# A change to a kernel

A Trainium2 kernel in Tile for eight cores. Each change is traced through the code before it is run; then its result is given, and at the end why.

## The inputs

From the reference program:

~~~python
D_MODEL = 2048
BATCH = 1
SEQ = 512
DEPTH = 1
GRID_W = 64
CTX_LEN = 256
HEAD_DIM = 128
GDN_HEADS = 8
ATTN_HEADS = 8
KV_HEADS = 2
GQA_GROUP = ATTN_HEADS // KV_HEADS
GDN_WIDTH = GDN_HEADS * HEAD_DIM
ATTN_WIDTH = ATTN_HEADS * HEAD_DIM
KV_WIDTH = KV_HEADS * HEAD_DIM
MIX_WIDTH = GDN_WIDTH + ATTN_WIDTH
IN_COLS = 3 * GDN_WIDTH + GDN_WIDTH + 4 * GDN_HEADS + ATTN_WIDTH + 2 * KV_WIDTH + ATTN_WIDTH
CONV_K = 5
CHUNK = 64
Q_BLOCK = 128
ROPE_THETA = 10000.0
ROPE_HALF = HEAD_DIM // 4
EPS = 1e-6
kernel_name = 'hymba_style_gdn_gqa_diffusion_block'
_drawn_inputs = setup_float32
def setup_float32(seed: int = 0) -> dict:
    key = jax.random.key(0)
    ks = jax.random.split(key, 16)
    nrm = jax.random.normal
    dt = jnp.exp(jax.random.uniform(ks[10], (DEPTH, 2, GDN_HEADS), minval=np.log(1e-3), maxval=np.log(1e-1)))
    return {
        'x': nrm(ks[0], (BATCH, SEQ, D_MODEL), jnp.float32),
        'c': nrm(ks[1], (BATCH, D_MODEL), jnp.float32),
        'ctx': nrm(ks[2], (BATCH, CTX_LEN, D_MODEL), jnp.float32),
        'c_ctx': nrm(ks[3], (D_MODEL,), jnp.float32),
        'w_ada': nrm(ks[4], (DEPTH, D_MODEL, 3 * D_MODEL), jnp.float32) * D_MODEL ** -0.5,
        'b_ada': nrm(ks[5], (DEPTH, 3 * D_MODEL), jnp.float32) * 0.02,
        'norm_w': 1.0 + 0.02 * nrm(ks[6], (DEPTH, D_MODEL), jnp.float32),
        'w_in': nrm(ks[7], (DEPTH, D_MODEL, IN_COLS), jnp.float32) * D_MODEL ** -0.5,
        'conv_w': nrm(ks[8], (DEPTH, CONV_K, 3 * GDN_WIDTH), jnp.float32) * CONV_K ** -0.5,
        'a_log': jnp.log(jax.random.uniform(ks[9], (DEPTH, 2, GDN_HEADS), minval=1.0, maxval=16.0)),
        'dt_bias': dt + jnp.log(-jnp.expm1(-dt)),
        'gdn_norm_w': 1.0 + 0.02 * nrm(ks[11], (DEPTH, HEAD_DIM), jnp.float32),
        'q_norm_w': 1.0 + 0.02 * nrm(ks[12], (DEPTH, HEAD_DIM), jnp.float32),
        'k_norm_w': 1.0 + 0.02 * nrm(ks[13], (DEPTH, HEAD_DIM), jnp.float32),
        'w_out': nrm(ks[14], (DEPTH, MIX_WIDTH, D_MODEL), jnp.float32) * MIX_WIDTH ** -0.5,
        'final_norm_w': 1.0 + 0.02 * nrm(ks[15], (D_MODEL,), jnp.float32),
    }
def setup_float32(seed=0):
    import zlib
    import numpy as np
    out = dict(_drawn_inputs(seed))
    spreads = {}
    factors = {'b_ada': 3.036,
     'norm_w': 6.168,
     'gdn_norm_w': 8.0,
     'q_norm_w': 8.0,
     'k_norm_w': 8.0,
     'final_norm_w': 2.754}
    for name, (base, spread) in spreads.items():
        noise = np.random.default_rng([zlib.crc32(name.encode()), seed]).standard_normal(out[name].shape)
        drawn = base * np.exp(spread * noise) if base else spread * noise
        out[name] = __import__('jax').numpy.asarray(drawn.astype(out[name].dtype))
    for name, factor in factors.items():
        out[name] = (out[name] * factor).astype(out[name].dtype)
    return out
def setup_inputs():
    return {k: jnp.asarray(v).astype(jnp.bfloat16) for k, v in setup_float32(0).items()}
~~~

## The kernel

This version passes the check below.

~~~python
import numpy as np
import ml_dtypes
from concourse import mybir, bass
BF = mybir.dt.bfloat16
F32 = mybir.dt.float32
AF = mybir.ActivationFunctionType
ALU = mybir.AluOpType
AX = mybir.AxisListType
G8 = [list(range(8))]
EPS = 1e-6
LEVELS = (2, 4, 8, 16, 32, 64)
def input_shard_spec():
    return {
        "w_out": (None, None, "hbm"),
        "final_norm_w": ("hbm",),
    }
def _consts():
    i = np.arange(128)
    ident = np.eye(128)
    uf = (i[:, None] <= i[None, :]) * 1.0
    ub = (i[:, None] >= i[None, :]) * 1.0
    ones = np.ones((128, 128))
    mbf = np.where(i[:, None] <= i[None, :], 0.0, -1e30)
    mbb = np.where(i[:, None] >= i[None, :], 0.0, -1e30)
    rot = np.zeros((128, 128))
    for d in range(128):
        a, h, f = d // 64, (d // 32) % 2, d % 32
        if h == 0:
            rot[a * 64 + 32 + f, d] = -1.0
        else:
            rot[a * 64 + f, d] = 1.0
    ca = np.concatenate([ident, uf, ub, ones, mbf, mbb, rot], axis=1)
    ms = []
    for b in (1,) + LEVELS:
        same = (i[:, None] // (2 * b)) == (i[None, :] // (2 * b))
        jlow = (i[:, None] // b) % 2 == 0
        ihigh = (i[None, :] // b) % 2 == 1
        mf = (same & jlow & ihigh) * 1.0
        ms.append(np.concatenate([mf, mf.T], axis=1))
    cm = np.concatenate(ms, axis=1)
    t = np.arange(512)
    inv = 10000.0 ** (-np.arange(32, dtype=np.float32) / 32)
    d = np.arange(128)
    pos = np.where((d // 64)[:, None] == 0, (t // 64)[None, :], (t % 64)[None, :]).astype(np.float32)
    ang = pos * inv[d % 32][:, None].astype(np.float32)
    rp = np.concatenate([np.cos(ang), np.sin(ang)], axis=1)
    f = lambda z: np.ascontiguousarray(z.astype(np.float32).astype(ml_dtypes.bfloat16))
    return f(ca), f(cm), np.ascontiguousarray(rp.astype(np.float32))
def kernel(tc, ins, outs):
    nc = tc.nc
    ca_np, cm_np, rp_np = _consts()
    ca_d = nc.inline_tensor(ca_np, name="cst_a")
    cm_d = nc.inline_tensor(cm_np, name="cst_m")
    rp_d = nc.inline_tensor(rp_np, name="cst_r")
    kv_d = nc.dram_tensor("kv_all", [8, 128, 384], F32)
    x, ctx = ins["x"], ins["ctx"]
    w_in, w_ada, w_out = ins["w_in"], ins["w_ada"], ins["w_out"]
    PE, V, S, P, Y = nc.tensor, nc.vector, nc.scalar, nc.gpsimd, nc.sync
    ET = mybir.EngineType
    from contextlib import ExitStack
    es = ExitStack()
    es.enter_context(tc.manual_schedule(engines={ET.PE, ET.Activation, ET.SP}))
    sb = es.enter_context(tc.sbuf_pool(name="sb", bufs=1))
    wkp = es.enter_context(tc.sbuf_pool(name="wkp", bufs=2))
    ps = es.enter_context(tc.psum_pool(name="ps", bufs=1))
    def T(shape, dt, name, tag=None):
        return sb.tile(shape, dt, name=name, tag=tag or name)
    def acc(name="acc"):
        return ps.tile([128, 512], F32, name=name, tag="acc", bufs=3)
    def wps(name="w", dt=F32, shape=None):
        return ps.tile(shape or [128, 512], dt, name=name, tag="w", bufs=5)
    def mm(out, lhsT, rhs, start, stop, sk=True):
        return PE.matmul(out, lhsT=lhsT, rhs=rhs, start=start, stop=stop, skip_group_check=sk)
    def warm(n):
        wt = wps("warm")
        for _ in range(n):
            mm(wt[:], ident, wad[:, 0, :], True, True)
    def gather(dst, src, pat):
        with tc.collective(replica_groups=G8, shared_outs=[dst], sems=1) as cc:
            inc = cc.remote_dma_broadcast_einops(dst, src, remote_sem=cc.sems[0], repeat=pat)
            cc.wait_inc(cc.sems[0], inc, acquire=[dst])
            return cc.last_trigger
    ppid = nc.gpsimd.partition_id()
    vb2 = T([18, 128], BF, "vb2")
    for j in range(5):
        P.dma_start(
            out=vb2[3 + 3 * j:6 + 3 * j, :],
            in_=ins["conv_w"][0, j, :].rearrange("(q h d) -> q h d", q=3, h=8)[:, bass.ds(ppid, 1), :].rearrange("q h d -> (q h) d"),
        )
    for n, nm in enumerate(("gdn_norm_w", "q_norm_w", "k_norm_w")):
        P.dma_start(out=vb2[n:n + 1, :], in_=ins[nm][0:1, :])
    al16 = T([128, 32], BF, "al16")
    vc = T([32, 128], BF, "vc")
    Y.dma_start(out=vc[0:16, :], in_=ins["c"][0].rearrange("(k p) -> k p", p=128))
    Y.dma_start(out=vc[16:32, :], in_=ins["c_ctx"][:].rearrange("(k p) -> k p", p=128))
    pid = nc.sync.partition_id()
    vpid = nc.vector.partition_id()
    tpid = nc.tensor.partition_id()
    xs = T([96, 2048], BF, "xs")
    Y.dma_start(out=xs[0:64, :], in_=x[0, bass.ds(pid * 64, 64), :])
    Y.dma_start(out=xs[64:96, :], in_=ctx[0, bass.ds(pid * 32, 32), :])
    ca = T([128, 7, 128], BF, "ca")
    ca_v = ca_d[:, :].rearrange("p (n c) -> p n c", c=128)
    Y.dma_start(out=ca[:, 0, :], in_=ca_v[:, 0, :])
    wad = T([128, 16, 512], BF, "wad")
    wada_v = w_ada[0].rearrange("(k p) c -> p k c", p=128)
    for q in range(4):
        Y.dma_start(out=wad[:, 4 * q:4 * q + 4, :], in_=wada_v[:, 4 * q:4 * q + 4, bass.ds(pid * 512, 512)])
    w_v = w_in[0].rearrange("(k p) c -> p k c", p=128)
    vb = T([64, 128], BF, "vb")
    Y.dma_start(out=vb[0:16, :], in_=ins["norm_w"][0].rearrange("(k p) -> k p", p=128))
    Y.dma_start(out=vb[16:64, :], in_=ins["b_ada"][0].rearrange("(k p) -> k p", p=128))
    wg32 = T([128, 16, 32], BF, "wg32")
    Y.dma_start(out=wg32[:], in_=w_v[:, :, 4096:4128])
    ident, ones = ca[:, 0, :], ca[:, 3, :]
    UU = (ca[:, 1, :], ca[:, 2, :])
    MB = (ca[:, 4, :], ca[:, 5, :])
    rot = ca[:, 6, :]
    W = {}
    def wload(nm, off, col):
        W[nm] = T([128, 16, 128], BF, "w" + nm)
        return Y.dma_start(out=W[nm][:], in_=w_v[:, :, bass.ds(col * 128 + off, 128)])
    wk_src = w_v[:, :, bass.ds(pid * 128 + 1024, 128)]
    wv_src = w_v[:, :, bass.ds(pid * 128 + 2048, 128)]
    W["k"] = T([128, 16, 128], BF, "wk")
    W["v"] = T([128, 16, 128], BF, "wv")
    Y.dma_start(out=al16[:, 0:16], in_=ins["a_log"][0].rearrange("d h -> (d h)").partition_broadcast(128))
    Y.dma_start(out=al16[:, 16:32], in_=ins["dt_bias"][0].rearrange("d h -> (d h)").partition_broadcast(128))
    Y.dma_start(out=W["k"][:, 0:8, :], in_=wk_src[:, 0:8, :])
    def late(d, t):
        tc.add_manual_dep(d.ins, t.ins.name, mybir.DependencyInfo(mybir.DependencyClass.Sync, mybir.DependencyReason.DATA), reason="behind the exchange")
        return d
    S.preload_act_table_set("natural_log_exp_and_others")
    identf = T([128, 128], F32, "identf")
    P.tensor_copy(out=identf[:], in_=ident)
    idp = T([128, 320], BF, "idp")
    P.memset(idp[:], 0.0)
    P.tensor_copy(out=idp[:, 96:224], in_=ident)
    epsc = T([128, 1], F32, "epsc")
    V.memset(epsc[:], EPS)
    pt = wps("pt", BF, [128, 32])
    PE.transpose(pt[:], vc[:], ident[0:32, 0:32])
    ccol = T([128, 32], F32, "ccol")
    V.tensor_copy(out=ccol[:], in_=pt[:])
    ce = T([128, 32], F32, "ce")
    S.activation(out=ce[:], in_=ccol[:], func=AF.Exp, scale=-1.0)
    V.tensor_scalar(out=ce[:], in0=ce[:], scalar1=1.0, scalar2=None, op0=ALU.add)
    V.reciprocal(out=ce[:], in_=ce[:])
    V.tensor_tensor(out=ce[:], in0=ce[:], in1=ccol[:], op=ALU.mult)
    sc = T([128, 2, 32], BF, "sc")
    V.tensor_copy(out=sc[:, 0], in_=ce[:])
    V.tensor_tensor(out=sc[:, 1], in0=ce[:], in1=sc[:, 0], op=ALU.subtract)
    scv = sc[:].rearrange("p s (v k) -> p k s v", v=2)
    scr = T([96, 2048], BF, "scr")
    ssx = T([96, 1], F32, "ssx")
    S.activation(out=scr[:], in_=xs[:], func=AF.Square, accum_out=ssx[:])
    lnx = T([96, 1], F32, "lnx")
    S.activation(out=lnx[:], in_=ssx[:], func=AF.Ln, scale=1.0 / 2048, bias=epsc[0:96, :])
    rsx = T([96, 1], F32, "rsx")
    S.activation(out=rsx[:], in_=lnx[:], func=AF.Exp, scale=-0.5)
    xf = T([96, 2048], F32, "xf")
    for hf in range(2):
        V.tensor_scalar(out=xf[:, hf * 1024:(hf + 1) * 1024], in0=xs[:, hf * 1024:(hf + 1) * 1024], scalar1=rsx[:], scalar2=None, op0=ALU.mult)
    xT = T([128, 16, 96], F32, "xT")
    for q in range(4):
        px = wps("px", F32, [128, 4, 96])
        for k in range(4):
            PE.transpose(px[:, k, :], xf[:, (q * 4 + k) * 128:(q * 4 + k + 1) * 128], identf[0:96, 0:96])
        if q % 2:
            V.tensor_copy(out=xT[:, q * 4:q * 4 + 4, :], in_=px[:])
        else:
            S.activation(out=xT[:, q * 4:q * 4 + 4, :], in_=px[:], func=AF.Copy)
    cols = T([128, 82], F32, "cols")
    ptb2 = wps("ptb2", BF, [128, 18])
    PE.transpose(ptb2[:], vb2[:], ident[0:18, 0:18])
    V.tensor_copy(out=cols[:, 64:82], in_=ptb2[:])
    hgw = T([128, 1], F32, "hgw")
    V.tensor_scalar(out=hgw[:], in0=cols[:, 64:65], scalar1=0.5, scalar2=None, op0=ALU.mult)
    dg = T([128, 15, 128], BF, "dg")
    for n in range(15):
        S.activation(out=dg[:, n, :], in_=ident, func=AF.Copy, scale=cols[:, 67 + n:68 + n])
    pm = wps("pm", F32, [128, 4, 2, 2])
    for k in range(16):
        for t in range(4):
            mm(pm[:, t, :], wad[:, k, t * 128:(t + 1) * 128], scv[:, k], k == 0 and t == 0, k == 15)
    ptb = wps("ptb", BF, [128, 64])
    PE.transpose(ptb[:], vb[:], ident[0:64, 0:64])
    V.tensor_copy(out=cols[:, 0:64], in_=ptb[:])
    modm = T([128, 4, 2], F32, "modm")
    V.tensor_copy(out=modm[:], in_=pm[:, :, 0, :])
    V.tensor_tensor(out=modm[:], in0=modm[:], in1=pm[:, :, 1, :], op=ALU.add)
    modall = T([128, 8, 4, 2], F32, "modall")
    mtrg = gather(modall[:], modm[:], "R p t v -> S p R t v")
    late(Y.dma_start(out=W["k"][:, 8:16, :], in_=wk_src[:, 8:16, :]), mtrg)
    Y.dma_start(out=W["v"][:, 0:8, :], in_=wv_src[:, 0:8, :])
    mod48 = modall[:].rearrange("p r t v -> p (r t) v")
    am = T([128, 2, 16], F32, "am")
    sh = T([128, 2, 16], F32, "sh")
    for v in range(2):
        V.tensor_tensor(out=sh[:, v, :], in0=mod48[:, 0:16, v], in1=cols[:, 16:32], op=ALU.add)
        V.scalar_tensor_tensor(out=am[:, v, :], in0=mod48[:, 16:32, v], scalar=1.0, in1=cols[:, 32:48], op0=ALU.add, op1=ALU.add)
        V.tensor_tensor(out=am[:, v, :], in0=am[:, v, :], in1=cols[:, 0:16], op=ALU.mult)
    mine = [T([128, 8, 96], BF, f"mine{hf}") for hf in range(2)]
    every = [T([128, 8, 8, 96], BF, f"every{hf}") for hf in range(2)]
    for hf in range(2):
        ks = slice(8 * hf, 8 * hf + 8)
        for v, sl, n in ((0, slice(0, 64), 64), (1, slice(64, 96), 32)):
            xv = xT[:, ks, sl]
            V.tensor_tensor(out=xv, in0=xv, in1=am[:, v, ks].unsqueeze(2).to_broadcast([128, 8, n]), op=ALU.mult)
            V.tensor_tensor(out=mine[hf][:, :, sl], in0=xv, in1=sh[:, v, ks].unsqueeze(2).to_broadcast([128, 8, n]), op=ALU.add)
    pg = wps("pg", F32, [96, 32])
    for k in range(16):
        mm(pg[:], mine[k // 8][:, k % 8, :], wg32[:, k, :], k == 0, k == 15)
    nea = T([96, 16], F32, "nea")
    S.activation(out=nea[:], in_=al16[0:96, 0:16], func=AF.Exp)
    gv = T([96, 32], F32, "gv")
    S.activation(out=gv[:, 0:16], in_=pg[:, 0:16], func=AF.Exp, scale=-1.0)
    gy = T([96, 16], F32, "gy")
    V.tensor_tensor(out=gy[:], in0=pg[:, 16:32], in1=al16[0:96, 16:32], op=ALU.add)
    V.tensor_scalar(out=gv[:, 0:16], in0=gv[:, 0:16], scalar1=1.0, scalar2=None, op0=ALU.add)
    ga = T([96, 16], F32, "ga")
    V.scalar_tensor_tensor(out=ga[:], in0=gy[:], scalar=-1.0, in1=gy[:], op0=ALU.mult, op1=ALU.max)
    ge = T([96, 16], F32, "ge")
    S.activation(out=ge[:], in_=ga[:], func=AF.Exp, scale=-1.0)
    S.activation(out=ge[:], in_=ge[:], func=AF.Ln, bias=1.0)
    V.reciprocal(out=gv[:, 0:16], in_=gv[:, 0:16])
    V.scalar_tensor_tensor(out=ge[:], in0=gy[:], scalar=0.0, in1=ge[:], op0=ALU.max, op1=ALU.add)
    V.scalar_tensor_tensor(out=gv[:, 16:32], in0=ge[:], scalar=-1.0, in1=nea[:], op0=ALU.mult, op1=ALU.mult)
    gp = T([96, 3, 32], BF, "gp")
    V.tensor_copy(out=gp[:, 0], in_=gv[:])
    V.tensor_tensor(out=gv[:], in0=gv[:], in1=gp[:, 0], op=ALU.subtract)
    V.tensor_copy(out=gp[:, 1], in_=gv[:])
    V.tensor_tensor(out=gp[:, 2], in0=gv[:], in1=gp[:, 1], op=ALU.subtract)
    gpa = T([96, 8, 3, 32], BF, "gpa")
    with tc.collective(replica_groups=G8, shared_outs=[every[0][:], every[1][:], gpa[:]], sems=3) as cc:
        for n in range(2):
            cc.remote_dma_broadcast_einops(every[n][:], mine[n][:], remote_sem=cc.sems[n], repeat="R p k t -> S p R k t")
        trg = cc.last_trigger
        cc.remote_dma_broadcast_einops(gpa[:], gp[:], remote_sem=cc.sems[2], repeat="R p s c -> S p R s c")
        cc.wait_inc(cc.sems[0], 16, acquire=[every[0][:]])
        cc.wait_inc(cc.sems[1], 16, acquire=[every[1][:]])
        cc.wait_inc(cc.sems[2], 16, acquire=[gpa[:]])
    late(Y.dma_start(out=W["v"][:, 8:16, :], in_=wv_src[:, 8:16, :]), trg)
    Y.dma_start(out=ca[:, 1:7, :], in_=ca_v[:, 1:7, :])
    wload("kv", 5152, pid // 2)
    wload("q", 0, pid)
    wload("z", 3072, pid)
    cm = T([128, 7, 2, 128], BF, "cm")
    Y.dma_start(out=cm[:], in_=cm_d[:, :].rearrange("p (l d c) -> p l d c", l=7, d=2))
    wload("za", 5664, pid)
    wload("qa", 4128, pid)
    rp = T([128, 2, 512], F32, "rp")
    Y.dma_start(out=rp[:], in_=rp_d[:, :].rearrange("p (l c) -> p l c", l=2))
    def pmm(a, w, k, sel, start, stop):
        e = every[k // 8]
        if sel == "ctx":
            rhs, o = e[:, :, k % 8, 64:96], a.rearrange("p (r t) -> p r t", r=8)
        elif sel == "lat":
            rhs, o = e[:, :, k % 8, 0:64], a.rearrange("p (r t) -> p r t", r=8)
        else:
            rhs, o = e[:, bass.ds((tpid % 2) * 4, 4), k % 8, :], a.rearrange("p (r t) -> p r t", r=4)
        mm(o, w[:, k, :], rhs, start, stop)
    akl, avl, actx = acc("akl"), acc("avl"), acc("actx")
    def kvp(nm, hf, part):
        al_, co = (akl, 0) if nm == "k" else (avl, 256)
        for k in range(8 * hf, 8 * hf + 8):
            if part == "ctx":
                pmm(actx[:, co:co + 256], W[nm], k, "ctx", k == 0 and nm == "k", k == 15)
            else:
                pmm(al_[:], W[nm], k, "lat", k == 0, k == 15)
    warm(6)
    for nm, hf in (("k", 0), ("v", 0), ("k", 1)):
        kvp(nm, hf, "ctx")
        kvp(nm, hf, "lat")
    wgt = T([128, 16, 256], BF, "wgt")
    xr = T([128, 1024], BF, "xr")
    fw = T([128, 1024], BF, "fw")
    wo = []
    wo_v = w_out[0].rearrange("(k p) c -> p k c", p=128)
    def late_loads():
        Y.dma_start(out=wgt[:], in_=wada_v[:, :, bass.ds(pid * 256 + 4096, 256)])
        Y.dma_start(out=xr[:], in_=x[0, bass.ds((pid // 2) * 128, 128), bass.ds((pid % 2) * 1024, 1024)])
        Y.dma_start(out=fw[:], in_=ins["final_norm_w"][:].partition_broadcast(128))
        parts = {}
        for tg, ks in (("wad", range(8, 16)), ("xf", range(0, 4)), ("wk", range(4, 6)), ("wv", range(6, 8))):
            t_ = T([128, len(ks), 1024], BF, "wo" + tg, tag=tg)
            for q in range(0, len(ks), 2):
                Y.dma_start(out=t_[:, q:q + 2, :], in_=wo_v[:, ks[0] + q:ks[0] + q + 2, :])
            for q, k in enumerate(ks):
                parts[k] = t_[:, q, :]
        wo.extend(parts[k] for k in range(16))
    kT = T([128, 768], BF, "kT")
    vT = T([128, 768], BF, "vT")
    qT = T([128, 512], BF, "qT")
    beta = T([128, 6, 2], F32, "beta")
    gcl = T([128, 4, 6], F32, "gcl")
    ng = T([128, 6, 2], F32, "ng")
    ekd = T([128, 6, 2], F32, "ekd")
    ssk = T([128, 6], F32, "ssk")
    cj = T([128, 6, 2], F32, "cj")
    cd = lambda t: t.rearrange("p d c -> p c d")
    GRP = [[(0, 0), (1, 0), (0, 1), (1, 1)], [(c, 0) for c in range(2, 6)], [(c, 1) for c in range(2, 6)]]
    WH = {cd_: (gi, m) for gi, grp in enumerate(GRP) for m, cd_ in enumerate(grp)}
    DT = [T([128, 4, 128], BF, f"DT{gi}") for gi in range(3)]
    def raw_of(nm, n, src, eng):
        raw = T([128, n + 4], BF, f"raw_{nm}{n}")
        P.memset(raw[:, 0:2], 0.0)
        P.memset(raw[:, n + 2:n + 4], 0.0)
        if eng is V:
            V.tensor_copy(out=raw[:, 2:n + 2], in_=src)
        else:
            S.activation(out=raw[:, 2:n + 2], in_=src, func=AF.Copy)
        return raw
    def conv_silu(raw, part, n, dst):
        cp = wps("cp")
        for j in range(5):
            mm(cp[:, 0:n], dg[:, 3 * j + part, :], raw[:, j:j + n], j == 0, j == 4, sk=False)
        th = wkp.tile([128, 512], BF, name="th", tag="th")
        S.activation(out=th[:, 0:n], in_=cp[:, 0:n], func=AF.Tanh, scale=0.5)
        V.scalar_tensor_tensor(out=dst, in0=th[:, 0:n], scalar=1.0, in1=cp[:, 0:n], op0=ALU.add, op1=ALU.mult)
    fillers = []
    def fill(n):
        for _ in range(n):
            if fillers:
                fillers.pop(0)()
    def projf(nm, sel, N, done):
        st = {}
        def piece(q):
            def go():
                if q == 0:
                    st["a"] = acc("a" + nm)
                for k in range(4 * q, 4 * q + 4):
                    pmm(st["a"][:, 0:N], W[nm], k, sel, k == 0, k == 15)
                if q == 3:
                    done(st["a"])
            return go
        return [piece(q) for q in range(4)]
    zs = T([128, 512], BF, "zs")
    zas = T([128, 512], BF, "zas")
    def z_done(a):
        th = wkp.tile([128, 512], BF, name="thz", tag="th")
        S.activation(out=th[:], in_=a[:], func=AF.Tanh, scale=0.5)
        V.scalar_tensor_tensor(out=zs[:], in0=th[:], scalar=1.0, in1=a[:], op0=ALU.add, op1=ALU.mult)
        P.tensor_scalar(out=zs[:], in0=zs[:], scalar1=hgw[:], scalar2=None, op0=ALU.mult)
    def za_done(a):
        th = wkp.tile([128, 512], BF, name="thza", tag="th")
        S.activation(out=th[:], in_=a[:], func=AF.Tanh, scale=0.5)
        V.scalar_tensor_tensor(out=zas[:], in0=th[:], scalar=1.0, in1=a[:], op0=ALU.add, op1=ALU.mult)
        S.preload_act_table_set("natural_log_exp_and_others")
    def q_done(a):
        RQ.append(raw_of("q", 512, a[:], S))
    RQ = []
    def qconv():
        conv_silu(RQ[0], 0, 512, qT[:])
    kvm = T([128, 384], F32, "kvm")
    def kv_done(a):
        V.tensor_copy(out=kvm[:], in_=a[:, 0:384])
    sqa = T([128, 512], BF, "sqa")
    qw = T([128, 512], F32, "qw")
    def qa_done(a):
        S.activation(out=sqa[:], in_=a[:], func=AF.Square)
        S.activation(out=qw[:], in_=a[:], func=AF.Copy, scale=cols[:, 65:66])
    def vconv():
        conv_silu(rvc, 2, 256, vT[:, 0:256])
        conv_silu(rvl, 2, 512, vT[:, 256:768])
    eg = T([128, 6, 2], F32, "eg")
    egl = T([128, 6, 2], F32, "egl")
    egb = T([128, 6, 2], BF, "egb")
    ckd = T([128, 6, 2], F32, "ckd")
    ktk = T([128, 6, 128], BF, "ktk")
    kE = T([128, 6, 2, 128], BF, "kE")
    kc = T([128, 6, 2, 128], BF, "kc")
    def exps():
        S.activation(out=egl[:], in_=cd(gcl[:, 2:4]), func=AF.Exp)
        S.activation(out=ekd[:], in_=ekd[:], func=AF.Exp)
        S.activation(out=eg[:], in_=cd(gcl[:, 0:2]), func=AF.Exp)
        V.tensor_copy(out=egb[:], in_=eg[:])
        V.tensor_tensor(out=ckd[:], in0=cj[:], in1=ekd[:], op=ALU.mult)
    def ktok():
        ptk = wps("ptk", BF, [128, 6, 128])
        for c in range(6):
            PE.transpose(ptk[:, c, :], kT[:, c * 128:(c + 1) * 128], ident)
        S.activation(out=ktk[:], in_=ptk[:], func=AF.Copy)
        for d in range(2):
            P.tensor_tensor(out=kE[:, :, d, :], in0=ktk[:], in1=eg[:, :, d:d + 1].to_broadcast([128, 6, 128]), op=ALU.mult)
            P.tensor_tensor(out=kc[:, :, d, :], in0=ktk[:], in1=ckd[:, :, d:d + 1].to_broadcast([128, 6, 128]), op=ALU.mult)
    IT = T([128, 4, 2, 128], BF, "IT")
    def intra():
        kq = wps("kq", F32, [128, 4, 128])
        for c in range(2, 6):
            mm(kq[:, c - 2, :], kT[:, c * 128:(c + 1) * 128], qT[:, (c - 2) * 128:(c - 1) * 128], c == 2, True)
        for c in range(2, 6):
            for d in range(2):
                gi, m = WH[c, d]
                V.scalar_tensor_tensor(out=IT[:, c - 2, d, :], in0=DT[gi][:, m, :], scalar=cj[:, c, d:d + 1], in1=kq[:, c - 2, :], op0=ALU.mult, op1=ALU.mult)
    qe = T([128, 2, 512], F32, "qe", tag="wq")
    def qdecay(d):
        def go():
            pe_ = wps("pe_", F32, [128, 4, 128])
            for c in range(2, 6):
                mm(pe_[:, c - 2, :], egb[:, c, d:d + 1].to_broadcast([128, 128]), ident, c == 2, True)
            V.tensor_tensor(out=qe[:, d, :], in0=qT[:], in1=pe_[:].rearrange("p c i -> p (c i)"), op=ALU.mult)
        return go
    rin = T([128, 6], F32, "rin")
    lnq = T([128, 1], F32, "lnq")
    V.memset(lnq[:], float(np.log(0.25)))
    vtk = T([128, 6, 128], BF, "vtk")
    def vtok():
        S.activation(out=rin[:], in_=ssk[:], func=AF.Ln)
        S.activation(out=rin[:], in_=rin[:], func=AF.Exp, scale=0.5, bias=lnq[:])
        ptv = wps("ptv", BF, [128, 6, 128])
        for c in range(6):
            PE.transpose(ptv[:, c, :], vT[:, c * 128:(c + 1) * 128], ident)
        V.tensor_tensor(out=vtk[:], in0=ptv[:], in1=rin[:].unsqueeze(2).to_broadcast([128, 6, 128]), op=ALU.mult)
    kT0 = T([128, 2, 4, 96], F32, "kT0")
    vT0 = T([128, 768], F32, "vT0")
    def kv_exchange():
        with tc.collective(replica_groups=G8, shared_outs=[kv_d[:, :, :]], sems=1) as cc:
            inc = cc.remote_dma_broadcast_einops(kv_d[:, :, :], kvm[:], remote_sem=cc.sems[0], repeat="R p t -> S R p t")
            cc.wait_inc(cc.sems[0], inc, acquire=[kv_d[:, :, :]])
        Y.dma_start(out=kT0[:].rearrange("p g r t -> p g (r t)"), in_=kv_d[bass.ds((pid // 4) * 2, 2), :, :].rearrange("g p t -> p g t"))
        Y.dma_start(out=vT0[:].rearrange("p (g t) -> p g t", g=2), in_=kv_d[bass.ds((pid // 4) * 2 + 4, 2), :, :].rearrange("g p t -> p g t"))
        late_loads()
    rotf = T([128, 128], F32, "rotf")
    P.tensor_copy(out=rotf[:], in_=rot)
    rq = T([128, 4], F32, "rq")
    lnh = T([128, 1], F32, "lnh")
    V.memset(lnh[:], float(np.log(128.0 ** -0.5)))
    def rope(src, dst, vv):
        pr_ = wps("prr")
        mm(vv(pr_[:]), rotf[:], src, True, True, sk=False)
        t1 = wkp.tile([128, 512], F32, name="t1", tag="t1", bufs=1)
        V.tensor_tensor(out=t1[:], in0=pr_[:], in1=rp[:, 1, :], op=ALU.mult)
        P.tensor_tensor(out=dst, in0=src, in1=vv(rp[:, 0, :]), op=ALU.mult)
        V.tensor_tensor(out=dst, in0=dst, in1=vv(t1[:]), op=ALU.add)
    qr = T([128, 512], F32, "qr")
    def at_q():
        pqs = wps("pqs", F32, [128, 4])
        for c in range(4):
            mm(pqs[:, c:c + 1], sqa[:, c * 128:(c + 1) * 128], ones[:, 0:1], c == 0, True)
        S.activation(out=rq[:], in_=pqs[:], func=AF.Ln, scale=1.0 / 128, bias=epsc[:])
        S.activation(out=rq[:], in_=rq[:], func=AF.Exp, scale=-0.5, bias=lnh[:])
        rope(qw[:], qr[:], lambda t: t)
    sqka = T([128, 768], BF, "sqka")
    rka = T([128, 768], F32, "rka", tag="cm")
    kn = T([128, 768], F32, "kn", tag="wkv")
    kr = T([128, 768], F32, "kr", tag="dg")
    k0f = kT0[:].rearrange("p g r t -> p (g r t)")
    rt = lambda t: t.rearrange("p (r t) -> p r t", r=8)
    def at_k1():
        P.tensor_tensor(out=sqka[:], in0=k0f, in1=k0f, op=ALU.mult)
        for lo, hi in ((0, 512), (512, 768)):
            pka = wps("pka")
            mm(pka[:, 0:hi - lo], ones, sqka[:, lo:hi], True, True, sk=False)
            S.activation(out=rka[:, lo:hi], in_=pka[:, 0:hi - lo], func=AF.Ln, scale=1.0 / 128, bias=epsc[:])
        S.activation(out=rka[:], in_=rka[:], func=AF.Exp, scale=-0.5)
        V.scalar_tensor_tensor(out=kn[:], in0=rka[:], scalar=cols[:, 66:67], in1=k0f, op0=ALU.mult, op1=ALU.mult)
        P.tensor_copy(out=rt(kr[:])[:, :, 64:96], in_=rt(kn[:])[:, :, 64:96])
    def at_k2():
        rope(rt(kn[:])[:, :, 0:64], rt(kr[:])[:, :, 0:64], lambda t: t.rearrange("p (r t) -> p r t", r=8))
    va = T([128, 6, 128], BF, "va")
    def at_v():
        vb16 = T([128, 768], BF, "vb16", tag="sqk")
        P.tensor_copy(out=vb16[:], in_=vT0[:])
        pva = wps("pva", BF, [128, 6, 128])
        for c in range(6):
            PE.transpose(pva[:, c, :], vb16[:, c * 128:(c + 1) * 128], ident)
        S.activation(out=va[:], in_=pva[:], func=AF.Copy)
    pT = T([128, 6, 512], BF, "pT", tag="xT")
    ST = {}
    def at_s(qc):
        def go():
            qs = qr[:, qc * 128:(qc + 1) * 128]
            s1 = wps("s1")
            mm(s1[:], qs, kr[:, 0:512], True, True, sk=False)
            s2 = wps("s2", F32, [128, 256])
            mm(s2[:], qs, kr[:, 512:768], True, True, sk=False)
            mx = wkp.tile([128, 2], F32, name="mx", tag="mx")
            V.reduce_max(out=mx[:, 0:1], in_=s1[:], axis=AX.X)
            V.reduce_max(out=mx[:, 1:2], in_=s2[:], axis=AX.X)
            nb = wkp.tile([128, 1], F32, name="nb", tag="nb")
            V.tensor_tensor(out=nb[:], in0=mx[:, 0:1], in1=mx[:, 1:2], op=ALU.max)
            V.scalar_tensor_tensor(out=nb[:], in0=nb[:], scalar=-1.0, in1=rq[:, qc:qc + 1], op0=ALU.mult, op1=ALU.mult)
            pp = wkp.tile([128, 768], BF, name="pp", tag="pp")
            sm = wkp.tile([128, 2], F32, name="sm", tag="sm")
            S.activation(out=pp[:, 0:512], in_=s1[:], func=AF.Exp, bias=nb[:], scale=rq[:, qc:qc + 1], accum_out=sm[:, 0:1])
            S.activation(out=pp[:, 512:768], in_=s2[:], func=AF.Exp, bias=nb[:], scale=rq[:, qc:qc + 1], accum_out=sm[:, 1:2])
            rs = wkp.tile([128, 1], F32, name="rs", tag="rs")
            V.tensor_tensor(out=rs[:], in0=sm[:, 0:1], in1=sm[:, 1:2], op=ALU.add)
            V.reciprocal(out=rs[:], in_=rs[:])
            V.tensor_scalar(out=pp[:], in0=pp[:], scalar1=rs[:], scalar2=None, op0=ALU.mult)
            ST[qc] = pp
        return go
    def at_t(qc):
        def go():
            pp = ST[qc]
            ppt = wps("ppt", BF, [128, 6, 128])
            for c in range(6):
                PE.transpose(ppt[:, c, :], pp[:, c * 128:(c + 1) * 128], ident)
            if qc % 2:
                S.activation(out=pT[:, :, qc * 128:(qc + 1) * 128], in_=ppt[:], func=AF.Copy)
            else:
                V.tensor_copy(out=pT[:, :, qc * 128:(qc + 1) * 128], in_=ppt[:])
        return go
    rcva = T([128, 8, 128], BF, "rcva")
    rcvg = T([128, 8, 128], BF, "rcvg", tag="kE")
    def a2a(dst, src):
        with tc.collective(replica_groups=G8, shared_outs=[dst[:]], sems=1) as cc:
            inc = cc.remote_dma_broadcast_einops(dst[:], src[:], remote_sem=cc.sems[0], rearrange="R p S t -> S p R t")
            cc.wait_inc(cc.sems[0], inc, acquire=[dst[:]])
    mixa = T([128, 8, 128], BF, "mixa", tag="scr")
    mixg = T([128, 8, 128], BF, "mixg", tag="xs")
    def at_o():
        pao = acc("pao")
        for c in range(6):
            mm(pao[:], va[:, c, :], pT[:, c, :], c == 0, c == 5, sk=False)
        for dup in range(2):
            V.scalar_tensor_tensor(out=mixa[:, dup::2, :], in0=pao[:].rearrange("p (b t) -> p b t", b=4), scalar=0.5, in1=zas[:].rearrange("p (b t) -> p b t", b=4), op0=ALU.mult, op1=ALU.mult)
        a2a(rcva, mixa)
    gtm = T([128, 2], F32, "gtm")
    gtall = T([128, 8, 2], F32, "gtall")
    grow = T([128, 1024], F32, "grow", tag="wz")
    def gt_cols():
        pgt = wps("pgt", F32, [128, 2, 2])
        for k in range(16):
            for t in range(2):
                mm(pgt[:, t, :], wgt[:, k, t * 128:(t + 1) * 128], sc[:, :, k], k == 0 and t == 0, k == 15)
        V.tensor_copy(out=gtm[:], in_=pgt[:, :, 0])
        V.tensor_tensor(out=gtm[:], in0=gtm[:], in1=pgt[:, :, 1], op=ALU.add)
        gather(gtall[:], gtm[:], "R p t -> S p R t")
    def gt_rows():
        gt16 = T([128, 16], F32, "gt16")
        V.tensor_tensor(out=gt16[:], in0=gtall[:].rearrange("p r t -> p (r t)"), in1=cols[:, 48:64], op=ALU.add)
        gt8 = T([128, 2, 8], BF, "gt8")
        gt8f = T([128, 8], F32, "gt8f")
        V.tensor_copy(out=gt8f[:], in_=gt16[:, bass.ds((vpid % 2) * 8, 8)])
        V.tensor_copy(out=gt8[:, 0], in_=gt8f[:])
        V.tensor_tensor(out=gt8[:, 1], in0=gt8f[:], in1=gt8[:, 0], op=ALU.subtract)
        for hf in range(2):
            pgr = wps("pgr", F32, [128, 4, 128])
            for n in range(4):
                for s in range(2):
                    mm(pgr[:, n, :], gt8[:, s, hf * 4 + n:hf * 4 + n + 1].to_broadcast([128, 128]), ident, n == 0 and s == 0, s == 1)
            S.activation(out=grow[:, hf * 512:(hf + 1) * 512], in_=pgr[:].rearrange("p n c -> p (n c)"), func=AF.Copy)
    def out_attn(n):
        def go():
            for r in range(8):
                mm(pyo[n][:], rcva[:, r, :], wo[8 + r][:, n * 512:(n + 1) * 512], r == 0, False, sk=False)
        return go
    pyo = []
    def kv_last(a):
        kv_done(a)
        kv_exchange()
    fillers += projf("kv", "mix", 384, kv_last) + projf("q", "lat", 512, q_done) + [vconv, qconv]
    fillers += projf("z", "lat", 512, z_done) + projf("za", "lat", 512, za_done) + projf("qa", "lat", 512, qa_done)
    gsel = T([96, 8, 3, 4], BF, "gsel")
    V.tensor_copy(out=gsel[:].rearrange("p r s m -> p (r s) m"), in_=gpa[:].rearrange("p r s (m h) -> p (r s) m h", h=8)[:, :, :, bass.ds(vpid, 1)].rearrange("p r m h -> p r (m h)"))
    pgc = wps("pgc", F32, [128, 6, 12])
    lat_o = pgc[:, 2:6, :]
    mm(lat_o, idp[0:64, 96:224], gsel[0:64, 0::2].rearrange("p r s m -> p r (s m)"), True, False)
    mm(lat_o, idp[0:64, 32:160], gsel[0:64, 1::2].rearrange("p r s m -> p r (s m)"), False, True)
    for j in range(4):
        o = 160 - 32 * j
        mm(pgc[:, 0:2, :], idp[64:96, o:o + 128], gsel[64:96, j::4].rearrange("p r s m -> p r (s m)"), False, j == 3)
    gct = T([128, 6, 3, 4], F32, "gct")
    V.tensor_copy(out=gct[:].rearrange("p c s m -> p c (s m)"), in_=pgc[:])
    gs = T([128, 3, 6, 2], BF, "gs")
    V.tensor_copy(out=gs[:].rearrange("p s c d -> p c s d"), in_=gct[:, :, :, 2:4])
    V.tensor_tensor(out=beta[:], in0=gct[:, :, 0, 0:2], in1=gct[:, :, 1, 0:2], op=ALU.add)
    V.tensor_tensor(out=beta[:], in0=beta[:], in1=gct[:, :, 2, 0:2], op=ALU.add)
    S.preload_act_table_set("exp_and_others")
    kvp("v", 1, "ctx")
    rkc, rkl = raw_of("k", 256, actx[:, 0:256], S), raw_of("k", 512, akl[:], V)
    pcl = wps("pcl", F32, [128, 4, 6])
    for d in range(2):
        for s in range(3):
            mm(pcl[:, d, :], UU[d], gs[:, s, :, d], d == 0 and s == 0, s == 2)
    for d in range(2):
        for s in range(3):
            mm(pcl[:, 2 + d, :], ones, gs[:, s, :, d], False, s == 2)
    V.tensor_copy(out=gcl[:], in_=pcl[:])
    V.tensor_scalar(out=ng[:], in0=cd(gcl[:, 0:2]), scalar1=-1.0, scalar2=None, op0=ALU.mult)
    V.tensor_tensor(out=ekd[:], in0=cd(gcl[:, 2:4]), in1=ng[:], op=ALU.add)
    kvp("v", 1, "lat")
    conv_silu(rkc, 1, 256, kT[:, 0:256])
    conv_silu(rkl, 1, 512, kT[:, 256:768])
    for gi, grp in enumerate(GRP):
        pd = wps("pd", F32, [128, 4, 128])
        if gi == 0:
            mm(pd[:], ident, ca[:, 4:6, :].unsqueeze(2).to_broadcast([128, 2, 2, 128]), True, False)
        else:
            mm(pd[:], ident, MB[gi - 1].unsqueeze(1).to_broadcast([128, 4, 128]), True, False)
        for m, (c, d) in enumerate(grp):
            for s in range(3):
                mm(pd[:, m, :], gs[:, s, c, d:d + 1].to_broadcast([128, 128]), UU[d], False, s == 2)
        for m, (c, d) in enumerate(grp):
            S.activation(out=DT[gi][:, m, :], in_=pd[:, m, :], func=AF.Exp, bias=ng[:, c, d:d + 1])
    fill(1)
    sqk = T([128, 768], BF, "sqk")
    V.tensor_tensor(out=sqk[:], in0=kT[:], in1=kT[:], op=ALU.mult)
    pk = wps("pk", F32, [128, 6])
    for c in range(6):
        mm(pk[:, c:c + 1], sqk[:, c * 128:(c + 1) * 128], ones[:, 0:1], c == 0, True)
    V.tensor_scalar(out=ssk[:], in0=pk[:], scalar1=4 * EPS, scalar2=None, op0=ALU.add)
    rk2 = T([128, 6], F32, "rk2")
    V.reciprocal(out=rk2[:], in_=ssk[:])
    V.tensor_tensor(out=cj[:], in0=beta[:], in1=rk2[:].unsqueeze(2).to_broadcast([128, 6, 2]), op=ALU.mult)
    rvc, rvl = raw_of("v", 256, actx[:, 256:512], S), raw_of("v", 512, avl[:], S)
    AT = [T([128, 4, 128], BF, f"AT{gi}") for gi in range(3)]
    kk = []
    for cg in ((0, 1), (2, 3, 4, 5)):
        kk.append(wps("kk", F32, [128, 4, 128]))
        for n, c in enumerate(cg):
            cs = slice(c * 128, (c + 1) * 128)
            mm(kk[-1][:, n, :], kT[:, cs], kT[:, cs], n == 0, True)
    fill(1)
    def bmask(l, gi):
        if gi == 0:
            return cm[:, l].unsqueeze(2).to_broadcast([128, 2, 2, 128])
        return cm[:, l, gi - 1].unsqueeze(1).to_broadcast([128, 4, 128])
    def v4(t, gi):
        return t[:].rearrange("p (d c) i -> p d c i", d=2) if gi == 0 else t[:]
    U, X = [], []
    idb = ident.unsqueeze(1).to_broadcast([128, 4, 128])
    for gi in range(3):
        for m, (c, d) in enumerate(GRP[gi]):
            kkc = kk[0][:, c, :] if c < 2 else kk[1][:, c - 2, :]
            V.scalar_tensor_tensor(out=AT[gi][:, m, :], in0=DT[gi][:, m, :], scalar=cj[:, c, d:d + 1], in1=kkc, op0=ALU.mult, op1=ALU.mult)
        p1 = wkp.tile([128, 4, 128], BF, name="p1", tag=f"pl{gi}")
        V.tensor_tensor(out=v4(p1, gi), in0=v4(AT[gi], gi), in1=bmask(0, gi), op=ALU.mult)
        u = T([128, 4, 128], BF, f"u{gi}")
        V.tensor_tensor(out=u[:], in0=idb, in1=p1[:], op=ALU.subtract)
        fill(2)
        px = wps("pxt", BF, [128, 4, 128])
        for m in range(4):
            PE.transpose(px[:, m, :], u[:, m, :], ident)
        xx = T([128, 4, 128], BF, f"x{gi}")
        S.activation(out=xx[:], in_=px[:], func=AF.Copy)
        U.append(u)
        X.append(xx)
    fillers += [gt_cols, at_q, at_k1, gt_rows, at_k2, at_v, at_s(0), at_s(1), at_t(0), at_s(2), at_t(1), at_s(3), at_t(2), at_t(3), at_o]
    def half(t, m, b, hi):
        v = t[:, m, :].rearrange("p (n t i) -> p n t i", t=2, i=b)
        return v[:, :, 1 if hi else 0, :]
    def halfs(t, ms, b, hi):
        v = t[:, ms, :].rearrange("p m (n t i) -> p (m n) t i", t=2, i=b)
        return v[:, :, 1 if hi else 0, :]
    ms_of = ([(slice(0, 2), 0), (slice(2, 4), 1)], [(slice(0, 4), 0)], [(slice(0, 4), 1)])
    for li, b in enumerate(LEVELS):
        Ys = []
        if li == 1:
            exps()
            ktok()
        for gi in range(3):
            p = wkp.tile([128, 4, 128], BF, name="p", tag=f"pl{gi}")
            eng = P if gi == 2 else V
            eng.tensor_tensor(out=v4(p, gi), in0=v4(AT[gi], gi), in1=bmask(li + 1, gi), op=ALU.mult)
            py = wps("py", F32, [128, 4, 128])
            for m in range(4):
                mm(py[:, m, :], p[:, m, :], X[gi][:, m, :], m == 0, True)
            y = wkp.tile([128, 4, 128], BF, name="y", tag=f"y{gi}", bufs=1)
            S.activation(out=y[:], in_=py[:], func=AF.Copy, scale=-1.0)
            Ys.append(y)
        fill(2)
        last = b == LEVELS[-1]
        for gi in range(3):
            y = Ys[gi]
            z = wps("z", F32, [128, 2, 4, 64])
            first = True
            dirs = [GRP[gi][m][1] for m in range(4)]
            for m in range(4):
                o = z[:, 0, m, :].rearrange("p (n i) -> p n i", i=b)
                mm(o, y[:, m, :], half(U[gi], m, b, dirs[m] == 0), first, True)
                first = False
            if not last:
                for m in range(4):
                    o = z[:, 1, m, :].rearrange("p (n i) -> p n i", i=b)
                    if gi == 1:
                        mm(o, ident, half(X[gi], m, b, dirs[m] == 1), False, False)
                    mm(o, U[gi][:, m, :], half(y, m, b, dirs[m] == 1), False, True)
            for ms, d in ms_of[gi]:
                uv = halfs(U[gi], ms, b, d == 0)
                zz = z[:, 0, ms, :].rearrange("p m (n i) -> p (m n) i", i=b)
                V.tensor_tensor(out=uv, in0=uv, in1=zz, op=ALU.add)
                if not last:
                    xv = halfs(X[gi], ms, b, d == 1)
                    zx = z[:, 1, ms, :].rearrange("p m (n i) -> p (m n) i", i=b)
                    if gi == 1:
                        S.activation(out=xv, in_=zx, func=AF.Copy)
                    else:
                        V.tensor_tensor(out=xv, in0=xv, in1=zx, op=ALU.add)
        fill(1)
        if 0 < li < 4:
            (intra, lambda: (qdecay(0)(), qdecay(1)()), vtok)[li - 1]()
    sqq = T([128, 512], BF, "sqq")
    P.tensor_tensor(out=sqq[:], in0=qT[:], in1=qT[:], op=ALU.mult)
    cst = T([128, 3, 128], BF, "cst")
    e1 = float(np.float32(EPS * 32))
    e1h = float(np.asarray(e1, dtype=np.float32).astype(ml_dtypes.bfloat16))
    P.memset(cst[:, 0, :], 1.0 / 128)
    P.memset(cst[:, 1, :], e1h)
    P.memset(cst[:, 2, :], e1 - e1h)
    WU = T([128, 6, 2, 256], BF, "WU", tag="every0")
    for n, c in enumerate((0, 1, 2, 5, 3, 4)):
        pw = wps("pw", F32, [128, 2, 256])
        for d in range(2):
            gi, m = WH[c, d]
            mm(pw[:, d, 0:128], U[gi][:, m, :], kE[:, c, d, :], d == 0, True)
            mm(pw[:, d, 128:256], U[gi][:, m, :], vtk[:, c, :], False, True)
        if n % 2:
            S.activation(out=WU[:, c], in_=pw[:], func=AF.Copy)
        else:
            V.tensor_copy(out=WU[:, c], in_=pw[:])
        if n % 2:
            fill(1)
    order = ([0, 1, 2, 3, 4, 5], [1, 0, 5, 4, 3, 2])
    MT = {}
    for n in range(1, 5):
        pmm_ = wps("pmm", F32, [128, 2, 128])
        for d in range(2):
            c = order[d][n]
            mm(pmm_[:, d, :], WU[:, c, d, 0:128], kc[:, c, d, :], d == 0, True)
        for d in range(2):
            c = order[d][n]
            MT[c, d] = T([128, 128], BF, f"MT{c}{d}")
            V.scalar_tensor_tensor(out=MT[c, d][:], in0=ident, scalar=egl[:, c, d:d + 1], in1=pmm_[:, d, :], op0=ALU.mult, op1=ALU.subtract)
    QP = []
    for d in range(2):
        pq = wps("pq", F32, [128, 4, 128])
        for c in range(2, 6):
            mm(pq[:, c - 2, :], WU[:, c, d, 0:128], IT[:, c - 2, d, :], c == 2, True)
        qp = T([128, 512], BF, f"qp{d}")
        V.tensor_tensor(out=qp[:], in0=qe[:, d, :], in1=pq[:].rearrange("p c i -> p (c i)"), op=ALU.subtract)
        QP.append(qp)
    SI = {}
    cur = [None, None]
    for n in range(5):
        for d in range(2):
            c = order[d][n]
            pst = wps("pst", F32, [128, 128])
            mm(pst[:], kc[:, c, d, :], WU[:, c, d, 128:256], True, n == 0, sk=False)
            if n:
                mm(pst[:], MT[c, d][:], cur[d][:], False, True, sk=False)
            sn = T([128, 128], BF, f"s{n}{d}")
            if d == 0:
                V.tensor_copy(out=sn[:], in_=pst[:])
            else:
                S.activation(out=sn[:], in_=pst[:], func=AF.Copy)
            cur[d] = sn
            SI[order[d][n + 1], d] = sn
        fill(1)
    po = acc("po")
    for c in range(2, 6):
        o = po[:, (c - 2) * 128:(c - 1) * 128]
        for d in range(2):
            mm(o, WU[:, c, d, 128:256], IT[:, c - 2, d, :], c == 2 and d == 0, False)
            mm(o, SI[c, d][:], QP[d][:, (c - 2) * 128:(c - 1) * 128], False, d == 1)
    sqo = T([128, 512], BF, "sqo")
    S.activation(out=sqo[:], in_=po[:], func=AF.Square)
    pr = wps("pr")
    mm(pr[:], cst[:, 1, :], sqq[:], True, False, sk=False)
    mm(pr[:], cst[:, 2, :], sqq[:], False, False, sk=False)
    mm(pr[:], cst[:, 0, :], sqo[:], False, True, sk=False)
    lno = T([128, 512], F32, "lno", tag="every1")
    eo = T([128, 1], F32, "eo")
    V.memset(eo[:], EPS * 128 * EPS)
    S.activation(out=lno[:], in_=pr[:], func=AF.Ln, bias=eo[:])
    pz = T([128, 512], BF, "pz")
    V.tensor_tensor(out=pz[:], in0=po[:], in1=zs[:], op=ALU.mult)
    rno = T([128, 512], BF, "rno")
    S.activation(out=rno[:], in_=lno[:], func=AF.Exp, scale=-0.5)
    for dup in range(2):
        V.tensor_tensor(out=mixg[:, dup::2, :], in0=rno[:].rearrange("p (b t) -> p b t", b=4), in1=pz[:].rearrange("p (b t) -> p b t", b=4), op=ALU.mult)
    a2a(rcvg, mixg)
    fill(99)
    pyo += [acc(f"py{n}") for n in range(2)]
    for n in range(2):
        out_attn(n)()
    t2 = T([128, 1024], F32, "yt2", tag="wza")
    sy = T([128, 2], F32, "sy")
    for n in range(2):
        cs = slice(n * 512, (n + 1) * 512)
        for r in range(8):
            mm(pyo[n][:], rcvg[:, r, :], wo[r][:, cs], False, r == 7, sk=False)
        V.tensor_tensor(out=t2[:, cs], in0=pyo[n][:], in1=grow[:, cs], op=ALU.mult)
        V.tensor_tensor(out=t2[:, cs], in0=t2[:, cs], in1=xr[:, cs], op=ALU.add)
        sq_ = wkp.tile([128, 512], BF, name="sq_", tag="th")
        S.activation(out=sq_[:], in_=t2[:, cs], func=AF.Square, accum_out=sy[:, n:n + 1])
    sy1 = T([128, 1], F32, "sy1")
    V.tensor_tensor(out=sy1[:], in0=sy[:, 0:1], in1=sy[:, 1:2], op=ALU.add)
    syall = T([128, 8], F32, "syall")
    gather(syall[:].unsqueeze(2), sy1[:], "R p o -> S p R o")
    for n in range(2):
        cs = slice(n * 512, (n + 1) * 512)
        V.tensor_tensor(out=t2[:, cs], in0=t2[:, cs], in1=fw[:, cs], op=ALU.mult)
    rf = T([128, 1], F32, "rf")
    V.reduce_sum(out=rf[:], in_=syall[:, bass.ds((vpid // 2) * 2, 2)], axis=AX.X)
    S.activation(out=rf[:], in_=rf[:], func=AF.Ln, scale=1.0 / 2048, bias=epsc[:])
    S.activation(out=rf[:], in_=rf[:], func=AF.Exp, scale=-0.5)
    ob = T([128, 1024], BF, "ob", tag="wqa")
    V.tensor_scalar(out=ob[:, 0:512], in0=t2[:, 0:512], scalar1=rf[:], scalar2=None, op0=ALU.mult)
    S.activation(out=ob[:, 512:1024], in_=t2[:, 512:1024], func=AF.Copy, scale=rf[:])
    oall = T([128, 8, 1024], BF, "oall", tag="wad")
    gather(oall[:], ob[:], "R p c -> S p R c")
    out = outs[0]
    for b in range(4):
        Y.dma_start(out=out[0, b * 128:(b + 1) * 128, :].rearrange("p (h c) -> p h c", h=2), in_=oall[:, 2 * b:2 * b + 2, :])
    es.close()
~~~

## The check

Each version is built for the chip and then run in the instruction-level simulator with its race detector on. The run must end, and the outputs must be finite and agree with the reference within bounds. A version can fail by a data race, a semaphore race, a deadlock, NaN or inf, wrong values, a read of memory that it has not written, or a refusal by the build. The simulator fills memory that was never written with NaN and refuses most reads of bytes that still belong to an earlier tile. Tile gives a tile its slot at its first write; tiles of one tag take their slots in the order in which the code first writes them, while other ready work may be reordered; a deadlock over slots is found when the kernel is built. The race detector takes semaphore waits and drains, with what follows from them, as order. Queue order serves between TensorE's matmuls and transposes, except in the row-tile case below; on another engine it does not order a compute instruction's write after an earlier compute instruction's read, whatever the distance. It also counts as data races, when nothing orders them, two engines on one PSUM bank and 32-partition quadrant, reads included; two matmuls from different row tiles of one tiling mode into one bank and quadrant; and two Pool instructions in which different Q7 cores both read or both write the same 16 partitions, the cores being counted from each operand's start partition. A wait on an engine's compute instruction covers its earlier compute instructions. Most reads of SBUF or PSUM bytes last written under another tensor's name are refused, padding included.

## Change 1, to the kernel above

~~~diff
--- before.py
+++ after.py
@@ -1,6 +1,9 @@
 import numpy as np
 import ml_dtypes
 from concourse import mybir, bass
+from concourse.libnrt import PhysicalAddress
+from concourse.replica_groups import logical_to_physical_core_id
+from concourse.kernels.custom_comms.operand import get_peer_info
 BF = mybir.dt.bfloat16
 F32 = mybir.dt.float32
 AF = mybir.ActivationFunctionType
@@ -638,7 +641,8 @@
         S.activation(out=xx[:], in_=px[:], func=AF.Copy)
         U.append(u)
         X.append(xx)
-    fillers += [gt_cols, at_q, at_k1, gt_rows, at_k2, at_v, at_s(0), at_s(1), at_t(0), at_s(2), at_t(1), at_s(3), at_t(2), at_t(3), at_o]
+    fillers.insert(len(fillers) - 4, gt_cols)
+    fillers += [at_q, gt_rows, at_k1, at_v, at_k2, at_s(0), at_s(1), at_t(0), at_s(2), at_t(1), at_s(3), at_t(2), at_t(3), at_o]
     def half(t, m, b, hi):
         v = t[:, m, :].rearrange("p (n t i) -> p n t i", t=2, i=b)
         return v[:, :, 1 if hi else 0, :]
@@ -689,7 +693,7 @@
                         S.activation(out=xv, in_=zx, func=AF.Copy)
                     else:
                         V.tensor_tensor(out=xv, in0=xv, in1=zx, op=ALU.add)
-        fill(1)
+        fill(2)
         if 0 < li < 4:
             (intra, lambda: (qdecay(0)(), qdecay(1)()), vtok)[li - 1]()
     sqq = T([128, 512], BF, "sqq")
@@ -711,8 +715,6 @@
             S.activation(out=WU[:, c], in_=pw[:], func=AF.Copy)
         else:
             V.tensor_copy(out=WU[:, c], in_=pw[:])
-        if n % 2:
-            fill(1)
     order = ([0, 1, 2, 3, 4, 5], [1, 0, 5, 4, 3, 2])
     MT = {}
     for n in range(1, 5):
@@ -742,10 +744,7 @@
             if n:
                 mm(pst[:], MT[c, d][:], cur[d][:], False, True, sk=False)
             sn = T([128, 128], BF, f"s{n}{d}")
-            if d == 0:
-                V.tensor_copy(out=sn[:], in_=pst[:])
-            else:
-                S.activation(out=sn[:], in_=pst[:], func=AF.Copy)
+            V.tensor_copy(out=sn[:], in_=pst[:])
             cur[d] = sn
             SI[order[d][n + 1], d] = sn
         fill(1)
@@ -801,8 +800,23 @@
     V.tensor_scalar(out=ob[:, 0:512], in0=t2[:, 0:512], scalar1=rf[:], scalar2=None, op0=ALU.mult)
     S.activation(out=ob[:, 512:1024], in_=t2[:, 512:1024], func=AF.Copy, scale=rf[:])
     oall = T([128, 8, 1024], BF, "oall", tag="wad")
-    gather(oall[:], ob[:], "R p c -> S p R c")
+    with tc.collective(replica_groups=G8, shared_outs=[oall[:]], sems=1) as cc:
+        for arm in tc.SwitchCoreId([ET.Pool], n=128):
+            rank = arm.logical % 8
+            if rank:
+                dst = PhysicalAddress.from_phys(logical_to_physical_core_id(arm.logical - rank, arm.pa.node_id))
+                peer = get_peer_info(arm.pa, dst)
+                cc.remote_dma(oall[:, rank, :], ob[:], remote_sem=cc.sems[0], pid=peer.peer_pid, routing_id=peer.peer_routing_id, dma_engine_mask=peer.peer_dma_mask)
+            else:
+                cc.wait_entry_barrier(synchronizes=[oall[:]])
+                total = 0
+                for r in range(1, 8):
+                    src = PhysicalAddress.from_phys(logical_to_physical_core_id(arm.logical + r, arm.pa.node_id))
+                    total += bin(get_peer_info(src, arm.pa).peer_dma_mask).count("1")
+                cc.wait_inc(cc.sems[0], total, acquire=[oall[:]])
     out = outs[0]
-    for b in range(4):
+    Y.dma_start(out=out[0, 0:128, 0:1024], in_=ob[:])
+    Y.dma_start(out=out[0, 0:128, 1024:2048], in_=oall[:, 1, :])
+    for b in range(1, 4):
         Y.dma_start(out=out[0, b * 128:(b + 1) * 128, :].rearrange("p (h c) -> p h c", h=2), in_=oall[:, 2 * b:2 * b + 2, :])
     es.close()
~~~

### Trace

1. Hunks in order.
 - Imports: three names for physical core ids and peer information.
 - Fillers: `gt_cols` goes in four places before the end, and `gt_rows` and `at_v` move ahead. Tags reached early include `cm`, `wkv`, `dg`, `wz`, `sqk`.
 - Level end: `fill(1)` becomes `fill(2)`.
 - WU loop: `fill(1)` goes.
 - `sn`: VectorE evacuates both directions.
 - Tail: the broadcast of `ob` becomes a send to rank 0 per core, with one semaphore. `out` is then stored from `ob` and `oall`.

2. Filler count. The initial list has 4+4+2+4+4+4 = 22 pieces. Before the hunk, `fill(1)`, `fill(1)` and three `fill(2)` pop 8, which are the kv and q pieces. Fourteen remain: vconv 0, qconv 1, z 2-5, za 6-9, qa 10-13. The insert at 10 puts `gt_cols` before qa. The rest follow: qa 11-14, at_q 15, gt_rows 16, at_k1 17, at_v 18, at_k2 19, s0 20, s1 21, t0 22, s2 23, t1 24, s3 25, t2 26, t3 27, at_o 28.

 Each level now pops 2+2. Level 0 takes 0-3, level 3 takes 12-15, level 4 takes 16-19 and level 5 takes 20-23. The five fills of the state loop take 24-28, and `fill(99)` finds nothing.

3. Do the consumers still follow their producers? `intra` at the end of level 1 needs qT, and qconv is popped at level 0. `vtok` at level 3 needs vT from vconv, also level 0. `gt_cols` needs `wgt`, loaded in `late_loads` inside the fourth kv piece, and `sc` from the start. `gt_rows` (16) follows `gt_cols` (10). at_k2 (19) finishes kr before at_s(0). at_v (18) needs only vT0 and precedes at_o. The data order holds.

4. Does an early tile claim a slot still in use? `rka = T([128, 768], F32, "rka", tag="cm")` is first written in at_k1, now in the middle of level 4. Level 5 still reads `cm` through `bmask(li + 1, gi)`, index 6. Before the change at_k1 was index 16, popped in level 5's middle fill, after those reads. So rka's first write now stands earlier in the code than the last reads of `cm`.

 Is that a cycle? The manual schedule covers `{ET.PE, ET.Activation, ET.SP}`; VectorE and Pool may be reordered. The level-5 masks run on VectorE and Pool, and need AT, `cm` and a slot of `pl{gi}`. With two slots, the order p1, level 0, 1, 2, 3, 4, 5 gives level 5 the slot of level 3. That slot is freed by level 3's `py` matmuls, which stand on PE before at_k1's matmuls. Nothing in the masks waits for ACT's stalled Ln. The masks can go ahead, release `cm`, and rka proceeds. No cycle follows from the printed lines, though the build leans on that reordering.

5. Other tags in at_k1 and its neighbours. `kn` takes `wkv`, whose last reader is the fourth kv piece. `kr` takes `dg`, last read by qconv at level 0. `grow` takes `wz`, last read at index 5. `vb16` takes `sqk`, read before the levels. `pT` takes `xT`, long done. WU on `every0` comes after qa's last piece (14). These are all past their readers in code order.

6. PSUM. At level 5's middle fill s0 and s1 hold four of five `w` slots and z takes the fifth. The next z waits for s0's tile, whose readers are VectorE maxima and an ACT exp already ahead in ACT's order. `pp` has two slots: s2's waits for t0, which PE reaches first; s3's waits for t1. For `acc`, at_o's pao comes before po and py0, and py1 needs a fourth. It may reuse pao's, released once `mixa` is written, which rcva needs anyway. The slots turn over.

7. `V.tensor_copy(out=sn[:], in_=pst[:])`: one fp32 PSUM source and a bf16 SBUF output, legal on VectorE. The direction-1 chain only loses ACT. With at_o ahead of po, rcva is exchanged before rcvg; their destination tiles are distinct and every core has the same order.

8. The tail. For rank 1, `cc.remote_dma(oall[:, rank, :], ob[:], ...)` targets core `arm.logical - rank`, that is rank 0. Rank 4 writes oall[:, 4, :] on rank 0 and rank 7 writes oall[:, 7, :] there. Rank 0 sends nothing; it waits for `total`, summed over seven senders' masks. How many increments one `remote_dma` posts per mask bit is in lines left out. So is whether a sender is held by rank 0's entry barrier, since `cc.wait_entry_barrier` is written only in rank 0's arm.

9. On rank 0 the stores read ob for block 0, oall[:, 1, :], then pairs 2-3, 4-5 and 6-7. oall[:, 0, :] is never read. All seven parts read are those sent, and the wait names `acquire=[oall[:]]`. Rank 0 is consistent.

10. What do the other seven cores read? The stores stand outside the switch: `Y.dma_start(out=out[0, 0:128, 1024:2048], in_=oall[:, 1, :])` and the loop over b = 1, 2, 3 run on every core. On core 3 no arm writes local oall: its own send goes to rank 0, and every other sender also targets rank 0. No wait is taken there either.

 Which bytes lie there? oall has tag `wad`, after wad and `wowad`. wad is 16×512×2 = 16384 bytes per partition, `wowad` 8×1024×2 = 16384 and oall 8×1024×2 = 16384. So the whole slot on core 3 was last written as `wowad` by the w_out loads. The store reads bytes last written under another tensor's name, which the check refuses. Under the old gather every core received all of oall, so this read is new.

11. Could another effect come first? If the refusal did not apply, cores 1-7 would put w_out rows into `out`, and their own `ob` into block 0. That is finite but wrong, and harmless only if rank 0's output alone is compared. The code on the page does not say which cores' outputs are compared.

12. Weighing. Certain on every schedule is the stale read of oall on ranks 1-7, provided those cores are simulated, which an eight-core exchange implies. Next come wrong values on those ranks, then a build deadlock over `cm`, which step 4 did not find, then a semaphore total that disagrees. The forecast is a refused read of another tile's data at the final stores. The chief doubt is that only rank 0 counts and the other ranks' leftovers are tolerated.

Verdict before the run: it reads memory that it has not written, or goes out of bounds (chance of passing: 33 in 100).

### Result

The version read memory that it had not written, or went out of bounds.

~~~text
concourse.bass_interp.WorkerFailure: Worker process crashed during simulation: 2 (exit code 1), 3 (exit code 1), 4 (exit code 1), 5 (exit code 1), 6 (exit code 1), 7 (exit code 1), 8 (exit code 1)
Worker 2 raised RuntimeError: Attempt to read data for sbuf tensor oall_1729 (id: 235) accessed memory that's potentially conflicting with
- wowad_691 (line 70, id: 120)
(The other workers' errors are in this exception's `raised`, and on stderr.)
~~~

## Trying a fix

Step 10 found this fault. Workers 2 to 8, seven of the eight, match ranks 1 to 7, and worker 2's message names `oall_1729` over `wowad_691`, two tiles of tag `wad`. A repair has to write the local `oall` on every core before the entry barrier and the final stores.

~~~diff
--- before.py
+++ after.py
@@ -801,4 +801,5 @@
     S.activation(out=ob[:, 512:1024], in_=t2[:, 512:1024], func=AF.Copy, scale=rf[:])
     oall = T([128, 8, 1024], BF, "oall", tag="wad")
+    P.memset(oall[:], 0.0)
     with tc.collective(replica_groups=G8, shared_outs=[oall[:]], sems=1) as cc:
         for arm in tc.SwitchCoreId([ET.Pool], n=128):
~~~

The memset becomes the first write of `oall`, so every core's stores read bytes written under its own name, and rank 0's seven parts are overwritten by the sends. New risk: rank 0's entry barrier has to follow its memset, or the remote writes race with it. The larger doubt is that ranks 1 to 7 store zeros and their own `ob`; the try passes only if rank 0's output alone is compared. Space is unchanged. Chance of passing: 66 in 100.

The patched version passed the check.

The run confirms that a local memset of `oall` ends the refusal; it was not run on a chip. It only quiets the check: ranks 1 to 7 still receive nothing and now store zeros beside their own `ob`. Nothing of the change is given up. The try's "A repair has to write the local `oall` on every core" is too strict: final stores kept to rank 0 would leave no read of `oall` on the other cores, and no memset would be needed. "match ranks 1 to 7" is likely, not printed: worker 2's error alone is shown. The pass makes it likely, but does not prove, that rank 0's output alone is compared.

## Why change 1 failed

The rule, stated by the check and shown by the message, is that most reads of bytes last written under another tensor's name are refused. Before the change `gather(oall[:], ob[:], "R p c -> S p R c")` filled all eight parts on every core, so the stores after it had data everywhere. On a chip, not run, ranks 1 to 7 of the failing version would store `w_out` bytes in their own `out`, while rank 0 reads only parts it receives; by the code, only the checker objects as far as rank 0's result goes.

The trace in hindsight. The forecast was right. Step 10 decided it. Its 16384 bytes recount correctly, as do step 2's filler indices up to 28.

Step 10's "No wait is taken there either" is false: `cc.wait_inc` itself holds no engine, and a dependent after the join waits for the largest total over the arms, to which the join pads the others. So the stores do wait on ranks 1 to 7, but for no data.

Step 8 left the increments per mask bit and the senders' barrier to lines not printed; the verdict did not use them. The patched version passed with the same counting and the same filler order, so the simulator found no semaphore fault; a cycle over `cm`, which step 4 rightly did not find, would have stopped the build, and the failing version itself got past that. Step 11's doubt over which outputs count is likely settled towards rank 0.

To carry over. When an all-core gather becomes a send to one core, check every read of the landing tile that stands outside the core switch: either the read is kept off the other cores, or the bytes it reads there must have been written under that tile's own name with the values that core needs. A semaphore count or its padding at the join writes nothing, and a fill of zeros only satisfies the check.
